# A change to a kernel

A Trainium2 kernel in raw Bass. Each change is traced through the code before it is run; then its result is given, and at the end why.

## The inputs

From the reference program:

~~~python
D_MODEL = 1024
BATCH = 1
SEQ = 1024
DEPTH = 1
RET_HEADS = 4
RET_HD = 64
GDN_HEADS = 4
GDN_HD = 128
HG_HEADS = 4
HG_HD = 64
RET_W = RET_HEADS * RET_HD
GDN_W = GDN_HEADS * GDN_HD
HG_W = HG_HEADS * HG_HD
MIX_W = RET_W + GDN_W + HG_W
CHUNK = 64
CONV_W = 4
ROPE_BASE = 10000.0
N_GROUPS = 4
EXP_PER_GROUP = 8
N_EXPERTS = N_GROUPS * EXP_PER_GROUP
TOP_K = 2
D_EXPERT = 512
MOE_BLOCK = 256
EPS = 1e-6
_SPLITS = (RET_W,) * 4 + (GDN_W,) * 3 + (GDN_HEADS, GDN_HEADS, GDN_W) + (HG_W,) * 4
IN_W = sum(_SPLITS)
_SPLIT_IDX = tuple(int(v) for v in np.cumsum(_SPLITS)[:-1])
kernel_name = 'hybrid_ret_gdn_hgrn2_hmoe'
_drawn_inputs = setup_inputs
def setup_inputs(seed: int = 0) -> dict:
    key = jax.random.key(seed)
    ks = jax.random.split(key, 20)
    f32 = jnp.float32
    def nrm(k, shape, scale):
        return jax.random.normal(k, shape, f32) * scale
    return {
        'x': nrm(ks[0], (BATCH, SEQ, D_MODEL), 1.0),
        'w_in': nrm(ks[1], (DEPTH, D_MODEL, IN_W), D_MODEL ** -0.5),
        'w_out': nrm(ks[2], (DEPTH, MIX_W, D_MODEL), MIX_W ** -0.5),
        'gdn_conv': nrm(ks[3], (DEPTH, CONV_W, 3 * GDN_W), CONV_W ** -0.5),
        'gdn_a_log': jnp.log(jax.random.uniform(ks[4], (DEPTH, GDN_HEADS), f32, 1.0, 16.0)),
        'gdn_dt_bias': nrm(ks[5], (DEPTH, GDN_HEADS), 0.5) - 2.0,
        'ret_norm': 1.0 + nrm(ks[6], (DEPTH, RET_W), 0.02),
        'gdn_norm': 1.0 + nrm(ks[7], (DEPTH, GDN_HD), 0.02),
        'hgrn_norm': 1.0 + nrm(ks[8], (DEPTH, HG_W), 0.02),
        'hgrn_lower_bounds': nrm(ks[9], (DEPTH, HG_W), 0.5),
        'attn_norm': 1.0 + nrm(ks[10], (DEPTH, D_MODEL), 0.02),
        'ffn_norm': 1.0 + nrm(ks[11], (DEPTH, D_MODEL), 0.02),
        'router_group': nrm(ks[12], (DEPTH, D_MODEL, N_GROUPS), D_MODEL ** -0.5),
        'router_expert': nrm(ks[13], (DEPTH, D_MODEL, N_EXPERTS), D_MODEL ** -0.5),
        'w_gate': nrm(ks[14], (DEPTH, N_EXPERTS, D_MODEL, D_EXPERT), D_MODEL ** -0.5),
        'w_up': nrm(ks[15], (DEPTH, N_EXPERTS, D_MODEL, D_EXPERT), D_MODEL ** -0.5),
        'w_down': nrm(ks[16], (DEPTH, N_EXPERTS, D_EXPERT, D_MODEL), D_EXPERT ** -0.5),
        'final_norm': 1.0 + nrm(ks[17], (D_MODEL,), 0.02),
    }
def setup_inputs(seed=0):
    import zlib
    import numpy as np
    out = dict(_drawn_inputs(seed))
    spreads = {}
    factors = {'ret_norm': 16.064,
     'gdn_norm': 13.272,
     'hgrn_norm': 18.575,
     'final_norm': 8.275,
     'ffn_norm': 4.179}
    for name, (base, spread) in spreads.items():
        noise = np.random.default_rng([zlib.crc32(name.encode()), seed]).standard_normal(out[name].shape)
        drawn = base * np.exp(spread * noise) if base else spread * noise
        out[name] = jnp.asarray(drawn.astype(out[name].dtype))
    for name, factor in factors.items():
        out[name] = (out[name] * factor).astype(out[name].dtype)
    return out
~~~

## The kernel

This version passes the check below. Parts that the changes do not touch are left out, as marked.

~~~python
from contextlib import ExitStack
import numpy as np
import concourse.bass as bass
from concourse import mybir
F32 = mybir.dt.float32
I32 = mybir.dt.int32
ALU = mybir.AluOpType
ACT = mybir.ActivationFunctionType
AX = mybir.AxisListType
P = 128
SEQ = 1024
DM = 1024
NT = SEQ // P
KD = DM // P
# ... lines 15 to 18 left out
GROUPS = ((1024, 384), (1408, 384), (1792, 384), (2176, 384), (3080, 512), (0, 512), (2560, 260), (2820, 260),
          (512, 512), (3592, 512))
NG = len(GROUPS)
# ... lines 22 to 30 stand in the diff
RSQRT_MAGIC = float(0x5F3759DF)
RET_GAMMA = [1.0 - 2.0 ** (-5.0 - h) for h in range(4)]
def const_layout():
    at, off = {}, 0
# ... lines 35 to 42 stand in the diff
EARLY = 128 + 8 + 8 + 8 + 48 + 8 + 2 + 288
def host_consts(given):
    at, n = const_layout()
    c = np.zeros((P, n), np.float32)
    def put(name, a):
        o, w = at[name]
        c[:, o:o + w] = np.asarray(a, np.float32).reshape(P, w)
# ... lines 50 to 71 left out
    lev = np.zeros((P, 8, P))
    for l in range(LEVELS):
        m = 2 ** l
        lev[:, l] = (p // (2 * m) == f // (2 * m)) & (p % (2 * m) < m) & (f % (2 * m) >= m)
    lev[:, 7] = p == f
    put("lev", lev)
# ... lines 78 to 86 stand in the diff
    put("g2", columns(given["ffn_norm"][0]))
    put("gm", np.concatenate([columns(given["ret_norm"][0])] + [columns(given["gdn_norm"][0])] * 4
                             + [columns(given["hgrn_norm"][0])], axis=1))
    put("conv", np.concatenate([columns(given["gdn_conv"][0, j]) for j in range(4)], axis=1))
# ... lines 91 to 100 left out
def bc(ap, n):
    return ap.unsqueeze(ap.ndim).to_broadcast(list(ap.shape) + [n])
def heads(ap, n):
    return ap.unsqueeze(1).to_broadcast([ap.shape[0], n, ap.shape[1]])
def build(nc, a, out, hn_d, h_d, y_d):
    ctx = ExitStack()
    with ctx:
        def sb(name, shape, dt=F32):
            return ctx.enter_context(nc.sbuf_tensor(name, shape, dt))
        sems = {}
        def sem(name):
            if name not in sems:
                sems[name] = ctx.enter_context(nc.semaphore(name))
            return sems[name]
        C_AT, C_N = const_layout()
        cst = sb("cst", [P, C_N])
        def cn(name):
            o, w = C_AT[name]
            return cst[:, o:o + w]
        ident = cn("ident")
        g1c, g2c, gmc, abrow, lbc = cn("g1"), cn("g2"), cn("gm"), cn("ab"), cn("lb")
# ... lines 122 to 131 left out
        used = [0]
        def part(n):
            o = used[0]
            used[0] += n
            assert used[0] <= BIG_N, used[0]
            return big[:, o:o + n]
        def three(ap, x, y):
            return ap.rearrange("p (a b) -> p a b", a=x, b=y)
# ... lines 140 to 156 left out
        S = three(part(512), 4, P)
# ... lines 158 to 170 left out
        mT = three(hE[:, 0:1024], KD, P)
        mix_used = used[0]
# ... lines 173 to 213 stand in the diff
        ssx, mx, rx, tx_ = [sc[:, 160 + NT * k:160 + NT * (k + 1)] for k in range(4)]
        dax, dae, dl, gcol, beta, gc, eG, eGL, ekd, bG, dxx = [sc[:, 8 + 4 * k:12 + 4 * k] for k in range(11)]
# ... lines 216 to 220 left out
        negA, lbv, oml = lbw[:, 0:2, :].rearrange("p a b -> p (a b)"), lbw[:, 2, :], lbw[:, 3, :]
        lbt = sb("lbt", [P, 4, 2])
# ... lines 223 to 229 stand in the diff
               "hn_stored": 32, "UT": LEVELS, "Z": LEVELS - 1, "Zs": LEVELS - 1, "dU": LEVELS - 1,
               "dT": LEVELS - 2, "tconv": 3, "cb_in": 3, "cy": 3, "cexp": 3, "cs": 3, "hKQ": 4, "tm": 2,
# ... lines 232 to 255 left out
        def _(sp):
            sp.dma_start(xin[:, :], x_view[0]).then_inc(sem("x0_loaded"), 16)
            sp.dma_start(cst[:, 0:EARLY], a["consts"][:, 0:EARLY]).then_inc(sem("early_loaded"), 16)
            def load_w(t, n, first=False):
                c0, w = GROUPS[n]
                for half in range(2):
                    if not (first and n < 2):
                        sp.wait_ge(sem("unit_used"), at("unit_used", t, 2 * n + half - 3))
# ... lines 264 to 270 left out
            def load_w_out(k0):
                sp.wait_ge(sem("x_sq"), 2)
# ... lines 273 to 277 left out
            sp.dma_start(cst[:, EARLY:], a["consts"][:, EARLY:]).then_inc(sem("consts_loaded"), 16)
            for n in range(2, NG):
                load_w(0, n)
                for t in ((1,), (2,), (3,), (4,), (5, 6), (7,), (), ())[n - 2]:
                    sp.dma_start(x_all[:, t, :], x_view[t]).then_inc(sem(f"x_all_loaded{t // 6}"), 16)
# ... lines 283 to 289 left out
            sp.wait_ge(sem("unit_used"), 2 * NG * NT)
            first_expert()
            sp.wait_ge(sem("wo"), NT)
            sp.dma_start(wexp[0][2], a["w_down"][0, 0].rearrange("(k p) n -> p k n", p=P)) \
                .then_inc(sem("down_loaded0"), 16)
            def load_matrix(m, par, e):
                name, rows = (("w_gate", "gu_loaded"), ("w_up", "gu_loaded"), ("w_down", "down_loaded"))[m]
                sp.dma_start(wexp[par][m], a[name][0, e].rearrange("(k p) n -> p k n", p=P)) \
# ... lines 298 to 304 stand in the diff
                load_matrix(2, par, e)
            sp.wait_ge(sem("blk_ready"), 1)
            pairs = sp.value_load(blki[0:1, NB_MAX:NB_MAX + 1], min_val=NB_MIN // 2, max_val=NB_MAX // 2)
            second = sp.value_load(blki[0:1, 1:2], min_val=0, max_val=NE - 1)
            sp.wait_ge(sem("idx_seen"), 2)
# ... lines 310 to 314 left out
            sp.wait_ge(sem("slots_ready"), 1)
# ... lines 316 to 324 stand in the diff
            t_ = nc.tensor
            E = Engine(pe, "pe_chain", 0)
            def transposes(bank, blocks, name):
# ... lines 328 to 340 left out
            def project(t, n, nxt, k0, k1):
                c0, w = GROUPS[n]
# ... lines 343 to 364 left out
            def mixer(i, nxt):
# ... lines 366 to 389 left out
                t_.matmul(ps[5][:, 0:4], cn("tri"), gcol, start=True, stop=True).then_inc(sem("Gsum"), 1)
# ... lines 391 to 426 left out
                for l in range(1, LEVELS):
                    E.wait("UT", i, l)
                    each_head(0, A, U, "Z")
                    if l <= 4:
# ... lines 431 to 436 left out
                        for q in range(2):
                            rows = slice(64 * q, 64 * q + 64)
                            for m in range(2):
                                lev = 2 * (l - 1) + m
# ... lines 441 to 515 left out
            pe.wait_ge(sem("picked"), 1)
# ... lines 517 to 561 stand in the diff
                gate_up(2 * q - 1, q - 1, 1)
                x_block(2 * q, q, 0)
                pe.wait_ge(sem("y0_ready"), 2 * q - 1)
                pe.wait_ge(sem("y1_ready"), 2 * q - 1)
# ... lines 566 to 569 left out
                pe.wait_ge(sem("y0_ready"), 2 * q)
                pe.wait_ge(sem("y1_ready"), 2 * q)
# ... lines 572 to 574 left out
            pe.wait_ge(sem("y0_ready"), last_pair * 2 + 1)
            pe.wait_ge(sem("y1_ready"), last_pair * 2 + 1)
            down(last_pair * 2, last_pair, 0)
            h_block(last_pair * 2 + 1)
            pe.wait_ge(sem("y0_ready"), last_pair * 2 + 2)
            pe.wait_ge(sem("y1_ready"), last_pair * 2 + 2)
            down(last_pair * 2 + 1, last_pair, 1)
        @block.scalar
        def _(act):
            s = nc.scalar
            E = Engine(act, "act_chain", ACT_LINKS)
            def copy_group(t, n):
                c0, w = GROUPS[n]
                E.wait("unit_used", t, 2 * n + 2)
                s.activation(pj[:, c0:c0 + w], ps[6 + n % 2][:, 0:w], ACT.Copy).then_inc(sem("proj_copied"), 1)
            def mixer(i, nxt):
# ... lines 591 to 594 left out
                for k in range(3):
                    E.wait("tconv", i, k + 1)
                    s.activation(cb[:, 4 * k:4 * k + 4, 3:131], b4(k), ACT.Copy).then_inc(sem("cb_in"), 1)
# ... lines 598 to 600 left out
                s.activation(hr, ps[3][:, :], ACT.Copy).then_inc(sem("hraw"), 1)
                E.wait("tr", i)
                s.activation(rqT, b4(4), ACT.Copy).then_inc(sem("rqT"), 1)
# ... lines 604 to 608 left out
                s.activation(gt[:, 768:1024], pj[:, C_HG:C_HG + 256], ACT.Tanh, scale=0.5).then_inc(sem("gexp"), 1)
# ... lines 610 to 612 left out
                def conv_tanh(part_):
                    E.wait("cy", i, part_ + 1)
                    c4 = slice(4 * part_, 4 * part_ + 4)
                    s.activation(ce12[:, c4, :], cy[:, c4, :], ACT.Tanh).then_inc(sem("cexp"), 1)
# ... lines 617 to 620 left out
                s.activation(ce[:, 0:1024], cy[:, 0:8, :], ACT.Square).then_inc(sem("csq"), 1)
# ... lines 622 to 630 left out
                s.activation(eGL, b4(0)[:, :, P - 1], ACT.Exp).then_inc(sem("gam"), 1)
                E.wait("rOU", i)
                s.activation(obuf[:, 0:256], ps[1][:, 0:256], ACT.Copy).then_inc(sem("r_out"), 1)
                group(3)
                E.wait("tkh", i)
                s.activation(khT, b4(3), ACT.Copy).then_inc(sem("khT"), 1)
# ... lines 637 to 647 left out
                s.activation(hkT, ps[3][:, 0:256], ACT.Copy).then_inc(sem("hkT"), 1)
                E.wait("hOU", i)
                s.activation(obuf[:, 768:1024], ps[1][:, 0:256], ACT.Copy, scale=0.5).then_inc(sem("h_out"), 1)
                E.wait("wT", i)
                s.activation(nwT, b4(0), ACT.Copy, scale=-1.0).then_inc(sem("nwT"), 1)
# ... lines 653 to 657 left out
                s.activation(vn, b4(4), ACT.Copy).then_inc(sem("vn"), 1)
                E.wait("od", i)
                s.activation(hQ[:, 0:1024], obuf, ACT.Square).then_inc(sem("o_sq"), 1)
                group(8)
                E.wait("h_ready", i)
                s.activation(hnb, hbuf[:, :], ACT.Square, accum_out=ss2).then_inc(sem("h_sq"), 1)
                group(9)
                E.wait("rt", i)
                s.activation(lg[:, i, :], ps[5][:, 32:68], ACT.Copy).then_inc(sem("logits"), 1)
            act.wait_ge(sem("x0_loaded"), 16)
            s.activation(x_junk, xin[:, :], ACT.Square, accum_out=ssx[:, 0:1]).then_inc(sem("x_sq"), 1)
# ... lines 669 to 685 left out
            mixer(NT - 1, False)
# ... lines 687 to 742 stand in the diff
            E = Engine(dve, "dve_chain", DVE_LINKS)
            link = E.link
            def tt(o, x, y, op):
                return v.tensor_tensor(o, x, y, op)
# ... lines 747 to 753 left out
            def seq(ins):
                chain[0] += 1
                ins.then_inc(sem("route_chain"), 1)
                dve.wait_ge(sem("route_chain"), chain[0])
            def pick(t0, t1):
# ... lines 759 to 767 left out
                elt, first, second, both = [x[:, at_, :] for x in (el, oh1, oh2, cnd)]
# ... lines 769 to 776 left out
                seq(v.scalar_tensor_tensor(elt, first, -BIG, elt, ALU.mult, ALU.add))
                seq(v.reduce_max(m2_[:, at_], elt, AX.X))
                first_of(second, elt, m2_[:, at_], NE)
# ... lines 780 to 786 stand in the diff
            def x_norm(t0, t1):
                link(v.tensor_scalar(mx[:, t0:t1], ssx[:, t0:t1], 1.0 / DM, EPS, ALU.mult, ALU.add))
                rsqrt(mx[:, t0:t1], rx[:, t0:t1], tx_[:, t0:t1])
# ... lines 790 to 793 left out
            def x_gain(t):
                E.wait("tx", t)
                tt(xnT[:, 0:4, :], b4(6), bc(g1c[:, 0:4], P), ALU.mult)
                tt(xnT[:, 4:8, :], b4(7), bc(g1c[:, 4:8], P), ALU.mult).then_inc(sem("xnT"), 1)
            def mixer(i, nxt, nxt2):
# ... lines 799 to 837 left out
                v.tensor_copy(gBr, bc(gcol, P)).then_inc(sem("gBr"), 1)
# ... lines 839 to 867 left out
                tt(khat, b4(3), bc(rqk[:, 4:8], P), ALU.mult).then_inc(sem("khat"), 1)
# ... lines 869 to 877 left out
                tt(Dg, Dg, heads(cn("pos_low"), 4), ALU.add).then_inc(sem("Dg"), 1)
                E.wait("vtok", i)
                tt(vb, b4(4), bc(beta, P), ALU.mult).then_inc(sem("vb"), 1)
                E.wait("hln", i)
                for j in range(2):
                    last = v.tensor_tensor_scan(hG[:, j, :], cn("ones"), he[:, j * P:(j + 1) * P], 0.0, ALU.mult,
                                                ALU.add)
# ... lines 885 to 896 left out
                tt(A, A, bc(beta, P), ALU.mult).then_inc(sem("A"), 1)
# ... lines 898 to 904 left out
                tt(U, U, heads(ident, 4), ALU.add).then_inc(sem("UT"), 1)
                E.wait("hexp", i)
                hE3, hQ3 = three(hE, LEVELS, 256), three(hQ, LEVELS, 256)
                def h_queries_keys(l):
                    lev = slice(2 * l - 2, min(2 * l, LEVELS))
# ... lines 910 to 914 left out
                    tt(hE3[:, lev, :], hE3[:, lev, :], heads(he[:, 256:512], n), ALU.mult).then_inc(sem("hKQ"), 1)
                h_queries_keys(1)
                for l in range(1, LEVELS):
                    E.wait("Z", i, l)
                    tt(Zs, b4(0), heads(cn("lev")[:, l * P:(l + 1) * P], 4), ALU.mult).then_inc(sem("Zs"), 1)
                    if l <= 3:
                        h_queries_keys(l + 1)
                    if l <= 4:
# ... lines 923 to 925 left out
                        lev = 2 * (l - 1)
# ... lines 927 to 960 left out
                tt(od, od, bc(sg4, P), ALU.mult).then_inc(sem("od"), 1)
# ... lines 962 to 978 left out
                tt(mT[:, 4:8, :], b4(2), bc(gmc[:, 4:8], P), ALU.mult).then_inc(sem("mT"), 1)
# ... lines 980 to 995 left out
                tt(mT[:, 4:8, :], b4(3), bc(g2c[:, 4:8], P), ALU.mult).then_inc(sem("h2T"), 1)
# ... lines 997 to 1028 left out
            v.engine_nop().then_inc(sem("r_shift"), 1)
            seq(tt(mrun[:, NT, :], mrun[:, NT - 1, :], cnd[:, NT - 1, :], ALU.add))
            v.engine_nop().then_inc(sem("picked"), 1)
# ... lines 1032 to 1035 left out
            seq(v.reciprocal(m1, m1))
            seq(tt(w12[:, 0, :], gm, m1, ALU.mult))
# ... lines 1038 to 1046 stand in the diff
            seq(v.tensor_scalar(base, base, float(BLK), None, ALU.mult))
            seq(tt(rk, ps[0][:, 0:256].rearrange("p (a b) -> p a b", a=NT), heads(base, NT), ALU.add))
            for k, oh in enumerate((oh1, oh2)):
                seq(tt(el, oh, rk, ALU.mult))
                seq(v.reduce_sum(dst[:, k, :], el, AX.X))
# ... lines 1052 to 1102 stand in the diff
                swiglu(2 * q - 1)
# ... lines 1104 to 1107 left out
                y_right(2 * q - 1, q - 1, 1)
            swiglu(last_pair * 2 + 1)
# ... lines 1110 to 1115 stand in the diff
                ins.then_inc(sem("comb_chain"), 1)
                dve.wait_ge(sem("comb_chain"), cc[0])
            def normed(t):
                dve.wait_ge(sem("c_sq"), t + 2)
# ... lines 1120 to 1142 stand in the diff
                    pool.wait_ge(sem("xsc"), i + 2)
                    pool.sem_inc(sem("pool_gate"), 1)
                    pool.dma_start(xin[:, :], x_view[i + 2]).then_inc(sem("x_loaded"), 16)
                E.wait("rot", i)
                pool.sem_inc(sem("pool_gate"), 1)
# ... lines 1148 to 1151 left out
                g.tensor_tensor(rqX, rqT[:, 0:2, :], three(cn("xi"), 2, P), ALU.mult).then_inc(sem("rqX"), 1)
                pool.wait_ge(sem("hbuf_free"), i + 1)
                pool.sem_inc(sem("pool_gate"), 1)
                pool.dma_start(hbuf[:, :], x_view[i]).then_inc(sem("xres_loaded"), 16)
                E.wait("gam", i)
                E.wait("khat", i)
# ... lines 1158 to 1164 stand in the diff
                E.wait("hn_ready", i)
                pool.sem_inc(sem("pool_gate"), 1)
                pool.dma_start(hn_v[i], hnb).then_inc(sem("hn_stored"), 16)
                E.wait("hn_stored", i)
                pool.sem_inc(sem("hbuf_free"), 1)
# ... lines 1170 to 1173 left out
            pool.sem_inc(sem("hbuf_free"), 1)
# ... lines 1175 to 1177 left out
                E.end()
            for i in range(NT - 2, NT):
# ... lines 1180 to 1215 stand in the diff
def kernel(**inputs):
# ... lines 1217 to 1225 left out
    for name, arr in given.items():
        arrays[f"in_{name}"] = arr
        aps[name] = nc.dram_tensor(f"in_{name}", arr.shape, _mybir.dt.from_np(arr.dtype), kind="ExternalInput").ap()
# ... lines 1229 to 1235 stand in the diff
~~~

## The check

Each version is built for the chip and then run in the instruction-level simulator with its race detector on. The run must end, and the outputs must be finite and agree with the reference within bounds. A version can fail by a data race, a semaphore race, a deadlock, NaN or inf, wrong values, a read of memory that it has not written, or a refusal by the build. The simulator fills memory that was never written with NaN and refuses most reads of bytes that still belong to an earlier tile. The race detector takes semaphore waits and drains, with what follows from them, as order. Queue order serves between TensorE's matmuls and transposes, except in the row-tile case below; on another engine it does not order a compute instruction's write after an earlier compute instruction's read, whatever the distance. It also counts as data races, when nothing orders them, two engines on one PSUM bank and 32-partition quadrant, reads included; two matmuls from different row tiles of one tiling mode into one bank and quadrant; and two Pool instructions in which different Q7 cores both read or both write the same 16 partitions, the cores being counted from each operand's start partition. A wait on an engine's compute instruction covers its earlier compute instructions. Most reads of SBUF or PSUM bytes last written under another tensor's name are refused, padding included.

## Change 1, to the kernel above

~~~diff
--- before.py
+++ after.py
@@ -22,9 +22,17 @@
 KH = 4
 NE, NGRP, EPG, DE = 32, 4, 8, 512
 KE = DE // P
-BLK = 128
-NB_MAX = 48
-NB_MIN = 16
+TG = 32
+CT = P // TG
+BLK = 96
+NG_B = BLK // TG
+HC = DE // CT
+YC = DM // CT
+NB_MAX = 54
+NB_MIN = 22
+N_GR = NB_MAX * NG_B
+GU = (2, 3, 7)
+N_CAP = 11
 EPS = 1e-6
 BIG = 1e30
 LEVELS = 7
@@ -35,8 +43,8 @@
     for name, n in (("ident", 128), ("g1", 8), ("g2", 8), ("gm", 8), ("conv", 48), ("ab", 8), ("lb", 2),
                     ("wr", 288), ("tri", 128), ("dmat", 512), ("xi", 256), ("zeta", 256), ("rdec", 2),
                     ("pair", 128), ("neg_up", 128), ("pos_low", 128), ("m0neg", 128), ("m0negT", 128),
-                    ("lev", 8 * 128), ("ones", 128), ("stri", 128), ("iota", 32), ("biota", NB_MAX), ("pcol", 1),
-                    ("c128", 8)):
+                    ("lev", 8 * 128), ("ones", 128), ("stri", 128), ("iota", 32), ("giota", N_GR), ("pcol", 1),
+                    ("c128", 8), ("caps", N_CAP), ("pmod", 128), ("jcol", 1), ("padcol", 1)):
         at[name] = (off, n)
         off += n
     return at, off
@@ -78,9 +86,13 @@
     put("m0negT", -lev[:, 0])
     put("m0neg", -lev[:, 0].T)
     put("iota", np.broadcast_to(np.arange(32) - 64, (P, 32)))
-    put("biota", np.broadcast_to(np.arange(NB_MAX), (P, NB_MAX)))
+    put("giota", np.broadcast_to(np.arange(N_GR), (P, N_GR)))
     put("pcol", np.arange(P))
-    put("c128", np.broadcast_to(np.arange(8) * BLK, (P, 8)))
+    put("c128", np.broadcast_to(np.arange(8) * P, (P, 8)))
+    put("caps", np.broadcast_to(np.arange(N_CAP) * BLK, (P, N_CAP)))
+    put("pmod", np.broadcast_to(np.arange(P) % TG, (P, P)))
+    put("jcol", np.arange(P) // TG - CT)
+    put("padcol", np.full(P, 4 * CT * SEQ))
     def columns(a):
         return np.asarray(a).reshape(-1, P).T
     put("g1", columns(given["attn_norm"][0]))
@@ -173,41 +185,48 @@
         x_all = wout.rearrange("p a b -> p (a b)").rearrange("p (t d) -> p t d", t=NT)
         x_junk = hE[:, 0:DM]
         used[0] = 0
-        wexp = [[three(part(4096), KD, DE), three(part(4096), KD, DE), three(part(4096), KE, DM)] for _ in range(2)]
-        xg = [part(DM) for _ in range(2)]
-        xT = three(part(DM), KD, P)
-        eg = part(DE)
-        hact = part(DE)
-        hT = three(part(DE), KE, P)
-        yo = [part(DM) for _ in range(2)]
+        wexp, wgu = [], []
+        for _ in range(2):
+            both = part(8192)
+            wgu.append(both.rearrange("p (m k n) -> p m k n", m=2, k=KD))
+            wexp.append([three(both[:, 0:4096], KD, DE), three(both[:, 4096:8192], KD, DE), three(part(4096), KE, DM)])
+        xg = [part(NG_B * YC) for _ in range(2)]
+        xT = three(part(KD * BLK), KD, BLK)
+        eg = three(part(NG_B * HC), NG_B, HC)
+        hact = three(part(NG_B * HC), NG_B, HC)
+        hT = three(part(NG_B * P), NG_B, P)
+        yo = [part(NG_B * YC) for _ in range(2)]
+        used[0] = 31232
         moe_used = used[0]
         el, oh1, oh2, cnd, rk = [three(part(256), NT, 32) for _ in range(5)]
         goh, gex = [three(part(NGRP * NT), NT, NGRP) for _ in range(2)]
         gm, m1, m2_, e2, ri = [part(NT) for _ in range(5)]
         cnt, nblk, incl, base = [part(NE) for _ in range(4)]
         cmp_ = part(NB_MAX * 32)
-        count_row = part(P)
         in_pos = three(part(2 * NT * P), 2 * NT, P)
-        in_blk = three(part(2 * NT * NB_MAX), 2 * NT, NB_MAX)
-        posi, blockn = [part(2 * NT).bitcast(I32) for _ in range(2)]
-        posf, blockf = [part(2 * NT) for _ in range(2)]
-        tokf = part(NT)
+        in_grp = three(part(2 * NT * N_GR), 2 * NT, N_GR)
+        in_wgt = three(part(2 * NT * N_GR), 2 * NT, N_GR)
+        posi, groupn = [part(2 * NT).bitcast(I32) for _ in range(2)]
+        posf, groupf, tokf = [part(2 * NT) for _ in range(3)]
+        padf, rowf = [part(N_GR) for _ in range(2)]
+        padi = part(N_GR).bitcast(I32)
+        used[0] = 42400
+        slots = part(N_GR).bitcast(I32)
+        wslot = part(N_GR)
+        w12, dst = [three(part(2 * NT), 2, NT) for _ in range(2)]
+        dsti = three(part(2 * NT).bitcast(I32), 2, NT)
+        blkt = part(NB_MAX + 2)
+        blki = part(NB_MAX + 2).bitcast(I32)
+        yrows = part(N_GR).bitcast(I32)
         used[0] = 0
-        cm_y1 = [part(DM) for _ in range(NT)]
-        cm_y2 = [part(DM) for _ in range(NT)]
+        cm_y = [part(2 * DM) for _ in range(NT)]
         assert used[0] <= 2 * 3 * 4096
         used[0] = moe_used
         cm_h = three(part(NT * DM), NT, DM)
         fgain = part(DM)
         mrun = sb("mrun", [P, NT + 1, 32])
-        w12 = sb("w12", [P, 2, NT])
-        dst = sb("dst", [P, 2, NT])
-        dsti = sb("dsti", [P, 2, NT], I32)
-        blkt = sb("blkt", [P, NB_MAX + 2])
-        blki = sb("blki", [P, NB_MAX + 2], I32)
-        slots = sb("slots", [P, NB_MAX], I32)
-        zrow = mrun[:, 0:NT, :].rearrange("p a b -> p (a b)")
-        idxs = [sb(f"idx{k}", [P, 1], I32) for k in range(2)]
+        idxs = [sb(f"idx{k}", [P, NG_B], I32) for k in range(2)]
+        ydst = [sb(f"ydst{k}", [P, NG_B], I32) for k in range(2)]
         ps = [ctx.enter_context(nc.psum_tensor(f"ps{k}", [P, 512], F32)) for k in range(8)]
         def b4(k):
             return ps[k][:, :].rearrange("p (a b) -> p a b", a=4)
@@ -223,7 +242,10 @@
         w_view = a["w_in"][0].rearrange("(k p) n -> p k n", p=P)
         x_view = a["x"][0].rearrange("(t p) d -> t p d", p=P)
         hn_v = hn_d.rearrange("(t p) d -> t p d", p=P)
-        h_v = h_d.rearrange("(t p) d -> t p d", p=P)
+        h_v = h_d[0:SEQ, :].rearrange("(t p) d -> t p d", p=P)
+        hn_q = hn_d.rearrange("t (j d) -> (t j) d", j=CT)
+        y_q = y_d.rearrange("t (j d) -> (t j) d", j=CT)
+        y_v = y_d.rearrange("(t p k) d -> t p (k d)", p=P, k=2)
         out_v = out[0].rearrange("(t p) d -> t p d", p=P)
         rot_v = a["rotary"].rearrange("(t p) d -> t p d", p=P)
         PER = {"unit_used": 2 * NG, "proj_copied": NG, "x_loaded": 16, "xres_loaded": 16, "rot_loaded": 16,
@@ -298,7 +320,7 @@
                     .then_inc(sem(f"{rows}{par}"), 16)
             def load_expert(b, par):
                 e = sp.value_load(blki[0:1, bass.ds(b, 1)], min_val=0, max_val=NE - 1)
-                sp.wait_ge(sem("gu_done"), b - 1)
+                sp.wait_ge(sem("gu_done"), NG_B * b - NG_B)
                 load_matrix(0, par, e)
                 load_matrix(1, par, e)
                 sp.wait_ge(sem("down_done"), b - 1)
@@ -316,9 +338,12 @@
             sp.wait_ge(sem("hn_stored"), 32 * NT)
             sp.dma_start(cm_h, h_d.rearrange("(t p) d -> p t d", p=P)).then_inc(sem("ch_loaded"), 16)
             sp.dma_start(fgain, a["final_norm"].partition_broadcast(P)).then_inc(sem("gain_loaded"), 16)
+            sp.wait_ge(sem("y_added"), 1)
+            for t in range(NT):
+                sp.dma_start(cm_y[t], y_v[t]).then_inc(sem(f"y_loaded{t}"), 16)
             for t in range(NT):
                 sp.wait_ge(sem("c_out"), t + 1)
-                sp.dma_start(out_v[t], cm_y1[t]).then_inc(sem("out_stored"), 16)
+                sp.dma_start(out_v[t], cm_y[t][:, 0:DM]).then_inc(sem("out_stored"), 16)
             sp.wait_ge(sem("out_stored"), 16 * NT)
         @block.tensor
         def _(pe):
@@ -517,45 +542,53 @@
             t_.matmul(ps[0][:, 0:256], cn("stri"), cnd, start=True, stop=False)
             t_.matmul(ps[0][:, 0:256], cn("ones"), mrun[:, 0:NT, :], start=False, stop=True)
             t_.matmul(ps[1][:, 0:32], cn("ones"), mrun[:, NT, :], start=True, stop=True).then_inc(sem("ranks"), 1)
-            for k in range(2 * NT):
-                if k % NT == 0:
-                    pe.wait_ge(sem("dst_ready"), k // NT + 1)
-                last = t_.matmul(ps[2][:, 0:NB_MAX], in_pos[:, k, :], in_blk[:, k, :], start=k == 0,
-                                 stop=k == 2 * NT - 1)
-            last.then_inc(sem("slots_summed"), 1)
+            for name, bank, rows, done in (("dst_ready", 2, in_grp, "slots_summed"), ("wgt_ready", 3, in_wgt, "weights_summed")):
+                for k in range(2 * NT):
+                    if k % NT == 0:
+                        pe.wait_ge(sem(name), k // NT + 1)
+                    last = t_.matmul(ps[bank][:, 0:N_GR], in_pos[:, k, :], rows[:, k, :], start=k == 0,
+                                     stop=k == 2 * NT - 1)
+                last.then_inc(sem(done), 1)
             pe.wait_ge(sem("blk_ready"), 1)
             pairs = pe.value_load(blki[0:1, NB_MAX:NB_MAX + 1], min_val=NB_MIN // 2, max_val=NB_MAX // 2)
             last_pair = pe.value_load(blki[0:1, NB_MAX + 1:NB_MAX + 2], min_val=NB_MIN // 2 - 1,
                                       max_val=NB_MAX // 2 - 1)
             def x_block(b, q, par):
-                pe.wait_ge(sem(f"tok_loaded{par}"), q * 16 + 16)
-                for k in range(KD):
+                pe.wait_ge(sem(f"tok_loaded{par}"), q * 16 * NG_B + 16 * NG_B)
+                for k in range(2 * NG_B):
                     last = t_.transpose(ps[k // 4][:, (k % 4) * P:(k % 4 + 1) * P], xg[par][:, k * P:(k + 1) * P],
                                         ident)
                 last.then_inc(sem("xt_done"), 1)
-            def gate_up(b, q, par):
+            def gate_up(b, q, par, first=False):
                 pe.wait_ge(sem("xT_ready"), b + 1)
+                if first:
+                    pe.wait_ge(sem("wslot_ready"), 1)
                 pe.wait_ge(sem(f"gu_loaded{par}"), q * 32 + 32)
-                for m, name in enumerate(("g_done", "gu_done")):
+                for t in range(NG_B):
                     for k in range(KD):
-                        last = t_.matmul(ps[2 + m][:, :], xT[:, k, :], wexp[par][m][:, k, :], start=k == 0,
-                                         stop=k == KD - 1)
-                    last.then_inc(sem(name), 1)
+                        for j in range(CT):
+                            last = t_.matmul(ps[GU[t]][TG * j:TG * (j + 1), 0:2 * HC],
+                                             xT[:, k, TG * t:TG * (t + 1)], wgu[par][:, :, k, HC * j:HC * (j + 1)],
+                                             start=k == 0, stop=k == KD - 1)
+                    last.then_inc(sem("gu_done"), 1)
             def h_block(b):
-                pe.wait_ge(sem("hact_ready"), b + 1)
-                for k in range(KE):
-                    last = t_.transpose(ps[4][:, k * P:(k + 1) * P], hact[:, k * P:(k + 1) * P], ident)
+                pe.wait_ge(sem("hact_ready"), NG_B * b + NG_B)
+                for t in range(NG_B):
+                    last = t_.transpose(ps[4][:, t * P:(t + 1) * P], hact[:, t, :], ident)
                 last.then_inc(sem("ht_done"), 1)
             def down(b, q, par):
                 pe.wait_ge(sem("hT_ready"), b + 1)
                 pe.wait_ge(sem(f"down_loaded{par}"), q * 16 + 16)
-                for n in range(2):
+                for t in range(NG_B):
+                    c0 = (t % 2) * YC
                     for k in range(KE):
-                        last = t_.matmul(ps[5 + n][:, :], hT[:, k, :], wexp[par][2][:, k, n * 512:(n + 1) * 512],
-                                         start=k == 0, stop=k == KE - 1)
+                        for j in range(CT):
+                            last = t_.matmul(ps[5 + t // 2][TG * j:TG * (j + 1), c0:c0 + YC],
+                                             hT[:, t, TG * k:TG * (k + 1)],
+                                             wexp[par][2][:, k, YC * j:YC * (j + 1)], start=k == 0, stop=k == KE - 1)
                 last.then_inc(sem("down_done"), 1)
             x_block(0, 0, 0)
-            gate_up(0, 0, 0)
+            gate_up(0, 0, 0, True)
             x_block(1, 0, 1)
             h_block(0)
             with pe.Fori(1, pairs) as q:
@@ -687,56 +720,42 @@
             act.wait_ge(sem("r_shift"), 1)
             s.activation(gex, gex, ACT.Exp)
             s.activation(e2, e2, ACT.Exp).then_inc(sem("r_exp"), 1)
-            act.wait_ge(sem("y_zeroed"), 16 * NT)
             act.wait_ge(sem("blk_ready"), 1)
             pairs = act.value_load(blki[0:1, NB_MAX:NB_MAX + 1], min_val=NB_MIN // 2, max_val=NB_MAX // 2)
             last_pair = act.value_load(blki[0:1, NB_MAX + 1:NB_MAX + 2], min_val=NB_MIN // 2 - 1,
                                       max_val=NB_MAX // 2 - 1)
-            act.sem_inc(sem("y_stored0"), 16)
-            act.sem_inc(sem("y_stored1"), 16)
+            act.sem_inc(sem("y_free0"), 1)
+            act.sem_inc(sem("y_free1"), 1)
             act.sem_inc(sem("y0_ready"), 1)
             act.sem_inc(sem("y1_ready"), 1)
             def silu_tanh(b):
-                act.wait_ge(sem("g_done"), b + 1)
-                s.activation(eg, ps[2][:, :], ACT.Tanh, scale=0.5).then_inc(sem("eg"), 1)
+                for t in range(NG_B):
+                    act.wait_ge(sem("gu_done"), NG_B * b + t + 1)
+                    s.activation(eg[:, t, :], ps[GU[t]][:, 0:HC], ACT.Tanh, scale=0.5).then_inc(sem("eg"), 1)
             def h_copy(b):
                 act.wait_ge(sem("ht_done"), b + 1)
-                s.activation(hT, b4(4), ACT.Copy).then_inc(sem("hT_ready"), 1)
+                s.activation(hT, three(ps[4][:, 0:NG_B * P], NG_B, P), ACT.Copy).then_inc(sem("hT_ready"), 1)
             def y_left(b, q, par):
                 act.wait_ge(sem("down_done"), b + 1)
-                act.wait_ge(sem(f"y_stored{par}"), q * 16 + 16)
+                act.wait_ge(sem(f"y_free{par}"), q + 1)
                 s.activation(yo[par][:, 0:512], ps[5][:, :], ACT.Copy).then_inc(sem("y0_ready"), 1)
-            def y_store(b, par):
-                act.wait_ge(sem("y0_ready"), b + 2)
-                act.wait_ge(sem("y1_ready"), b + 2)
-                act.dma_start(y_d[bass.ds(b * BLK, BLK), :], yo[par]).then_inc(sem(f"y_stored{par}"), 16)
             silu_tanh(0)
             h_copy(0)
             with act.Fori(1, pairs) as q:
                 silu_tanh(2 * q - 1)
                 y_left(2 * q - 2, q - 1, 0)
                 h_copy(2 * q - 1)
-                y_store(2 * q - 2, 0)
                 silu_tanh(2 * q)
                 y_left(2 * q - 1, q - 1, 1)
                 h_copy(2 * q)
-                y_store(2 * q - 1, 1)
             silu_tanh(last_pair * 2 + 1)
             y_left(last_pair * 2, last_pair, 0)
             h_copy(last_pair * 2 + 1)
-            y_store(last_pair * 2, 0)
             y_left(last_pair * 2 + 1, last_pair, 1)
-            y_store(last_pair * 2 + 1, 1)
-            def scaled(t):
-                act.wait_ge(sem("c_root"), t // 2 + 1)
-                for o in (t, t + 1):
-                    s.activation(cm_y2[o], cm_h[:, o, :], ACT.Copy, scale=rx[:, o:o + 1]).then_inc(sem("c_scaled"), 1)
             for t in range(NT):
                 act.wait_ge(sem("c_sum"), t + 1)
-                s.activation(cm_y1[t], cm_h[:, t, :], ACT.Square, accum_out=ssx[:, t:t + 1]).then_inc(sem("c_sq"), 1)
-                if t >= 3 and t % 2 == 1:
-                    scaled(t - 3)
-            scaled(NT - 2)
+                s.activation(cm_y[t][:, 0:DM], cm_h[:, t, :], ACT.Square, accum_out=ssx[:, t:t + 1]) \
+                    .then_inc(sem("c_sq"), 1)
         @block.vector
         def _(dve):
             v = nc.vector
@@ -780,7 +799,6 @@
                 seq(tt(e2[:, at_], m2_[:, at_], m1[:, at_], ALU.subtract))
                 seq(tt(both, first, second, ALU.add))
             def count_before():
-                dve.wait_ge(sem("y_zeroed"), 16 * NT)
                 seq(v.memset(mrun[:, 0, :], 0.0))
                 for t in range(NT - 1):
                     seq(tt(mrun[:, t + 1, :], mrun[:, t, :], cnd[:, t, :], ALU.add))
@@ -1038,9 +1056,9 @@
             seq(tt(w12[:, 1, :], w12[:, 0, :], e2, ALU.mult))
             dve.wait_ge(sem("ranks"), 1)
             seq(v.tensor_copy(cnt, ps[1][:, 0:32]))
-            c8 = cmp_[:, 0:256].rearrange("p (a b) -> p a b", a=32)
-            seq(tt(c8, bc(cnt, 8), heads(cn("c128"), 32), ALU.is_gt))
-            seq(v.reduce_sum(nblk, c8, AX.X))
+            caps = three(cmp_[:, 0:NE * N_CAP], NE, N_CAP)
+            seq(tt(caps, bc(cnt, N_CAP), heads(cn("caps"), NE), ALU.is_gt))
+            seq(v.reduce_sum(nblk, caps, AX.X))
             seq(v.tensor_scalar(nblk[:, 0:1], nblk[:, 0:1], 1.0, None, ALU.max))
             seq(v.tensor_tensor_scan(incl, cn("ones")[:, 0:32], nblk, 0.0, ALU.mult, ALU.add))
             seq(tt(base, incl, nblk, ALU.subtract))
@@ -1052,51 +1070,77 @@
             dsf = dst[:, :, :].rearrange("p a b -> p (a b)")
             seq(v.tensor_copy(dsti[:, :, :].rearrange("p a b -> p (a b)"), dsf))
             dsi = dsti[:, :, :].rearrange("p a b -> p (a b)")
-            v.tensor_scalar(posi, dsi, BLK - 1, None, ALU.bitwise_and)
-            seq(v.tensor_scalar(blockn, dsi, BLK.bit_length() - 1, None, ALU.logical_shift_right))
-            v.tensor_copy(blockf, blockn)
+            v.tensor_scalar(posi, dsi, TG - 1, None, ALU.bitwise_and)
+            seq(v.tensor_scalar(groupn, dsi, TG.bit_length() - 1, None, ALU.logical_shift_right))
+            v.tensor_copy(groupf, groupn)
+            seq(v.tensor_scalar(tokf[:, 0:NT], cn("c128"), cn("pcol"), 2.0, ALU.add, ALU.mult))
+            v.tensor_scalar(tokf[:, NT:], tokf[:, 0:NT], 2.0, None, ALU.add)
+            seq(v.tensor_scalar(tokf[:, 0:NT], tokf[:, 0:NT], 1.0, None, ALU.add))
             seq(v.tensor_copy(posf, posi))
-            v.tensor_scalar(tokf, cn("c128"), cn("pcol"), None, ALU.add)
-            v.tensor_scalar(posf, posf, 1.0, None, ALU.add)
-            seq(v.tensor_tensor_scan(count_row, cn("ones"), cn("ones"), 0.0, ALU.mult, ALU.add))
-            seq(tt(in_blk, heads(cn("biota"), 2 * NT), bc(blockf, NB_MAX), ALU.is_equal))
-            for k in range(2):
-                seq(tt(in_blk[:, k * NT:(k + 1) * NT, :], in_blk[:, k * NT:(k + 1) * NT, :], bc(tokf, NB_MAX),
-                       ALU.mult))
-            for k in range(2):
-                tt(in_pos[:, k * NT:(k + 1) * NT, :], heads(count_row, NT), bc(posf[:, k * NT:(k + 1) * NT], P),
-                   ALU.is_equal).then_inc(sem("dst_ready"), 1)
-            c48 = cmp_.rearrange("p (a b) -> p a b", a=NB_MAX)
-            seq(tt(c48, heads(incl, NB_MAX), bc(cn("biota"), NE), ALU.is_le))
-            seq(v.reduce_sum(blkt[:, 0:NB_MAX], c48, AX.X))
+            for k in range(2 * NT):
+                v.tensor_scalar(in_pos[:, k, :], cn("pmod"), posf[:, k:k + 1], None, ALU.is_equal)
+                last = v.tensor_scalar(in_grp[:, k, :], cn("giota"), groupf[:, k:k + 1], tokf[:, k:k + 1],
+                                       ALU.is_equal, ALU.mult)
+                if k % NT == NT - 1:
+                    last.then_inc(sem("dst_ready"), 1)
+            biota = cn("giota")[:, 0:NB_MAX]
+            c54 = cmp_.rearrange("p (a b) -> p a b", a=NB_MAX)
+            seq(tt(c54, heads(incl, NB_MAX), bc(biota, NE), ALU.is_le))
+            seq(v.reduce_sum(blkt[:, 0:NB_MAX], c54, AX.X))
             seq(v.tensor_scalar(blkt[:, 0:NB_MAX], blkt[:, 0:NB_MAX], float(NE - 1), None, ALU.min))
-            seq(v.tensor_scalar(cmp_[:, 0:NB_MAX // 2], cn("biota")[:, 0:NB_MAX // 2], 2.0, incl[:, NE - 1:NE],
+            seq(v.tensor_scalar(cmp_[:, 0:NB_MAX // 2], biota[:, 0:NB_MAX // 2], 2.0, incl[:, NE - 1:NE],
                                 ALU.mult, ALU.is_lt))
             seq(v.reduce_sum(blkt[:, NB_MAX:NB_MAX + 1], cmp_[:, 0:NB_MAX // 2], AX.X))
             seq(v.tensor_scalar(blkt[:, NB_MAX + 1:NB_MAX + 2], blkt[:, NB_MAX:NB_MAX + 1], -1.0, None, ALU.add))
             v.tensor_copy(blki[:, :], blkt[:, :]).then_inc(sem("blk_ready"), 1)
             dve.wait_ge(sem("slots_summed"), 1)
-            v.tensor_copy(slots[:, :], ps[2][:, 0:NB_MAX]).then_inc(sem("slots_ready"), 1)
+            rows = ps[2][:, 0:N_GR]
+            seq(v.tensor_scalar(padf, rows, 0.0, cn("padcol"), ALU.is_equal, ALU.mult))
+            seq(v.scalar_tensor_tensor(rowf, rows, float(CT), padf, ALU.mult, ALU.add))
+            seq(v.tensor_scalar(rowf, rowf, cn("jcol"), None, ALU.add))
+            seq(v.tensor_copy(yrows[:, :], rowf))
+            seq(v.tensor_scalar(slots[:, :], yrows[:, :], 3, None, ALU.logical_shift_right))
+            seq(v.tensor_scalar(slots[:, :], slots[:, :], 2, None, ALU.logical_shift_left))
+            seq(v.tensor_scalar(padi, yrows[:, :], 3, None, ALU.bitwise_and))
+            v.tensor_tensor(slots[:, :], slots[:, :], padi, ALU.bitwise_or).then_inc(sem("slots_ready"), 1)
+            wsc = w12[:, :, :].rearrange("p a b -> p (a b)")
+            for k in range(2 * NT):
+                last = v.tensor_scalar(in_wgt[:, k, :], cn("giota"), groupf[:, k:k + 1], wsc[:, k:k + 1], ALU.is_equal,
+                                       ALU.mult)
+                if k % NT == NT - 1:
+                    last.then_inc(sem("wgt_ready"), 1)
             dve.wait_ge(sem("blk_ready"), 1)
             pairs = dve.value_load(blki[0:1, NB_MAX:NB_MAX + 1], min_val=NB_MIN // 2, max_val=NB_MAX // 2)
             last_pair = dve.value_load(blki[0:1, NB_MAX + 1:NB_MAX + 2], min_val=NB_MIN // 2 - 1,
                                       max_val=NB_MAX // 2 - 1)
             def x_gain2(b):
                 dve.wait_ge(sem("xt_done"), b + 1)
-                tt(xT[:, 0:4, :], b4(0), bc(g2c[:, 0:4], P), ALU.mult)
-                tt(xT[:, 4:8, :], b4(1), bc(g2c[:, 4:8], P), ALU.mult).then_inc(sem("xT_ready"), 1)
+                gains = bc(g2c.rearrange("p (j c) -> p c j", c=2), TG)
+                for t in range(NG_B):
+                    c0 = (t % 2) * 2 * P
+                    last = tt(xT[:, :, TG * t:TG * (t + 1)].rearrange("p (j c) n -> p c j n", c=2),
+                              ps[t // 2][:, c0:c0 + 2 * P].rearrange("p (c j n) -> p c j n", c=2, j=CT), gains, ALU.mult)
+                last.then_inc(sem("xT_ready"), 1)
             def swiglu(b):
-                dve.wait_ge(sem("eg"), b + 1)
-                v.scalar_tensor_tensor(eg, eg, 1.0, ps[2][:, :], ALU.add, ALU.mult).then_inc(sem("swiglu_step"), 1)
-                dve.wait_ge(sem("swiglu_step"), b + 1)
-                dve.wait_ge(sem("gu_done"), b + 1)
-                v.scalar_tensor_tensor(hact, eg, 0.5, ps[3][:, :], ALU.mult, ALU.mult) \
-                    .then_inc(sem("hact_ready"), 1)
+                for t in range(NG_B):
+                    bank = ps[GU[t]]
+                    dve.wait_ge(sem("eg"), NG_B * b + t + 1)
+                    v.scalar_tensor_tensor(eg[:, t, :], eg[:, t, :], 1.0, bank[:, 0:HC], ALU.add, ALU.mult) \
+                        .then_inc(sem("swiglu_step"), 1)
+                    dve.wait_ge(sem("swiglu_step"), NG_B * b + t + 1)
+                    v.scalar_tensor_tensor(hact[:, t, :], eg[:, t, :], wslot[:, bass.ds(b * NG_B + t, 1)],
+                                           bank[:, HC:2 * HC], ALU.mult, ALU.mult) \
+                        .then_inc(sem("hact_ready"), 1)
             def y_right(b, q, par):
                 dve.wait_ge(sem("down_done"), b + 1)
-                dve.wait_ge(sem(f"y_stored{par}"), q * 16 + 16)
-                v.tensor_copy(yo[par][:, 512:1024], ps[6][:, :]).then_inc(sem("y1_ready"), 1)
+                dve.wait_ge(sem(f"y_free{par}"), q + 1)
+                v.tensor_copy(yo[par][:, 512:], ps[6][:, 0:YC]).then_inc(sem("y1_ready"), 1)
+            v.memset(xg[0], 0.0)
+            v.memset(xg[1], 0.0).then_inc(sem("x_cleared"), 1)
             x_gain2(0)
+            dve.wait_ge(sem("weights_summed"), 1)
+            seq(v.tensor_scalar(wslot[:, :], ps[3][:, 0:N_GR], 0.5, None, ALU.mult))
+            v.engine_nop().then_inc(sem("wslot_ready"), 1)
             swiglu(0)
             x_gain2(1)
             with dve.Fori(1, pairs) as q:
@@ -1110,6 +1154,7 @@
             y_right(last_pair * 2, last_pair, 0)
             y_right(last_pair * 2 + 1, last_pair, 1)
             dve.wait_ge(sem("ch_loaded"), 16)
+            dve.wait_ge(sem("gain_loaded"), 16)
             cc = [0]
             def cseq(ins):
                 cc[0] += 1
@@ -1120,23 +1165,20 @@
                 two = slice(t, t + 2)
                 cseq(v.tensor_scalar(mx[:, two], ssx[:, two], 1.0 / DM, EPS, ALU.mult, ALU.add))
                 rsqrt(mx[:, two], rx[:, two], tx_[:, two], cseq)
-                v.engine_nop().then_inc(sem("c_root"), 1)
+                for o in (t, t + 1):
+                    v.scalar_tensor_tensor(cm_y[o][:, 0:DM], cm_h[:, o, :], rx[:, o:o + 1], fgain, ALU.mult, ALU.mult) \
+                        .then_inc(sem("c_out"), 1)
             for t in range(NT):
-                dve.wait_ge(sem(f"rows_loaded{t}"), 32)
+                dve.wait_ge(sem(f"y_loaded{t}"), 16)
                 hrow = cm_h[:, t, :]
-                cseq(v.scalar_tensor_tensor(hrow, cm_y1[t], w12[:, 0, t:t + 1], hrow, ALU.mult, ALU.add))
-                v.scalar_tensor_tensor(hrow, cm_y2[t], w12[:, 1, t:t + 1], hrow, ALU.mult, ALU.add) \
-                    .then_inc(sem("c_sum"), 1)
+                cseq(tt(hrow, hrow, cm_y[t][:, 0:DM], ALU.add))
+                tt(hrow, hrow, cm_y[t][:, DM:2 * DM], ALU.add).then_inc(sem("c_sum"), 1)
                 if t >= 2 and t % 2 == 0:
                     normed(t - 2)
             normed(NT - 2)
         @block.gpsimd
         def _(pool):
             g = nc.gpsimd
-            g.memset(zrow, 0.0).then_inc(sem("zeros"), 1)
-            pool.wait_ge(sem("zeros"), 1)
-            spare = y_d[NB_MIN * BLK:, :].rearrange("(p a) (h c) -> p (a h) c", p=P, c=256)
-            rows = spare.shape[1] // NT
             E = Engine(pool, "pool_chain", 1)
             def mixer(i, nxt, nxt2):
                 if nxt2:
@@ -1158,7 +1200,6 @@
                 g.tensor_tensor(kdec, khat, bc(ekd, P), ALU.mult)
                 E.link(g.tensor_tensor(bG, beta, eG, ALU.mult))
                 g.tensor_tensor(kb, khat, bc(bG, P), ALU.mult).then_inc(sem("keys"), 1)
-                pool.dma_start(spare[:, bass.ds(i * rows, rows), :], heads(zrow, rows)).then_inc(sem("y_zeroed"), 16)
                 E.wait("h_ready", i)
                 pool.sem_inc(sem("pool_gate"), 1)
                 pool.dma_start(h_v[i], hbuf[:, :]).then_inc(sem("hn_stored"), 16)
@@ -1180,36 +1221,50 @@
                 E.start(i)
                 mixer(i, i < NT - 1, False)
                 E.end()
-            pool.wait_ge(sem("y_zeroed"), 16 * NT)
+            pool.wait_ge(sem("x_cleared"), 1)
             pool.wait_ge(sem("slots_ready"), 1)
             pool.wait_ge(sem("hn_stored"), 32 * NT)
             def gather(b, par, first):
                 if not first:
                     pool.wait_ge(sem("xt_done"), b - 1)
-                g.tensor_copy(idxs[par][:, :], slots[:, bass.ds(b, 1)]).then_inc(sem("idx_ready"), 1)
+                g.tensor_copy(idxs[par][:, :], slots[:, bass.ds(b * NG_B, NG_B)]).then_inc(sem("idx_ready"), 1)
                 pool.wait_ge(sem("idx_ready"), b + 1)
                 pool.sem_inc(sem("idx_seen"), 1)
-                g.indirect_dma_start(xg[par], None, hn_d, bass.IndirectOffsetOnAxis(ap=idxs[par][:, :], axis=0)) \
-                    .then_inc(sem(f"tok_loaded{par}"), 16)
+                for t in range(NG_B):
+                    g.indirect_dma_start(xg[par][:, t * YC:(t + 1) * YC], None, hn_q,
+                                         bass.IndirectOffsetOnAxis(ap=idxs[par][:, t:t + 1], axis=0),
+                                         bounds_check=CT * SEQ - 1, oob_is_err=False).then_inc(sem(f"tok_loaded{par}"), 16)
+            def add_rows(b, q, par):
+                pool.wait_ge(sem("y0_ready"), b + 2)
+                pool.wait_ge(sem("y1_ready"), b + 2)
+                g.tensor_copy(ydst[par][:, :], yrows[:, bass.ds(b * NG_B, NG_B)]).then_inc(sem("ydst_ready"), 1)
+                pool.wait_ge(sem("ydst_ready"), b + 1)
+                pool.sem_inc(sem("pool_gate"), 1)
+                for t in range(NG_B):
+                    g.indirect_dma_start(y_q, bass.IndirectOffsetOnAxis(ap=ydst[par][:, t:t + 1], axis=0),
+                                         yo[par][:, t * YC:(t + 1) * YC], None, bounds_check=2 * CT * SEQ - 1,
+                                         oob_is_err=False).then_inc(sem(f"y_sent{par}"), 16)
+            def rows_added(q, par):
+                pool.wait_ge(sem(f"y_sent{par}"), q * 16 * NG_B + 16 * NG_B)
+                pool.sem_inc(sem(f"y_free{par}"), 1)
             gather(0, 0, True)
             gather(1, 1, True)
             pool.wait_ge(sem("blk_ready"), 1)
             pairs = pool.value_load(blki[0:1, NB_MAX:NB_MAX + 1], min_val=NB_MIN // 2, max_val=NB_MAX // 2)
+            last_pair = pool.value_load(blki[0:1, NB_MAX + 1:NB_MAX + 2], min_val=NB_MIN // 2 - 1,
+                                        max_val=NB_MAX // 2 - 1)
             with pool.Fori(1, pairs) as q:
                 gather(2 * q, 0, False)
+                add_rows(2 * q - 2, q - 1, 0)
                 gather(2 * q + 1, 1, False)
-            pool.wait_ge(sem("y_stored0"), pairs * 16 + 16)
-            pool.wait_ge(sem("y_stored1"), pairs * 16 + 16)
-            pool.sem_inc(sem("idx_seen"), 1)
-            for t in range(NT):
-                for k, rows in enumerate((cm_y1, cm_y2)):
-                    g.indirect_dma_start(rows[t], None, y_d,
-                                         bass.IndirectOffsetOnAxis(ap=dsti[:, k, t:t + 1], axis=0)) \
-                        .then_inc(sem(f"rows_loaded{t}"), 16)
-            pool.wait_ge(sem("gain_loaded"), 16)
-            for t in range(NT):
-                pool.wait_ge(sem("c_scaled"), t + 1)
-                g.tensor_tensor(cm_y1[t], cm_y2[t], fgain, ALU.mult).then_inc(sem("c_out"), 1)
+                rows_added(q - 1, 0)
+                add_rows(2 * q - 1, q - 1, 1)
+                rows_added(q - 1, 1)
+            add_rows(last_pair * 2, last_pair, 0)
+            rows_added(last_pair, 0)
+            add_rows(last_pair * 2 + 1, last_pair, 1)
+            rows_added(last_pair, 1)
+            pool.sem_inc(sem("y_added"), 1)
 IN_NAMES = ("x", "w_in", "w_out", "gdn_conv", "gdn_a_log", "gdn_dt_bias", "ret_norm", "gdn_norm", "hgrn_norm",
             "hgrn_lower_bounds", "attn_norm", "ffn_norm", "router_group", "router_expert", "w_gate", "w_up", "w_down",
             "final_norm")
@@ -1229,7 +1284,7 @@
     out = nc.dram_tensor("out_0", (1, SEQ, DM), F32, kind="ExternalOutput").ap()
     hn_d = nc.dram_tensor("hn_rows", (SEQ, DM), F32, kind="Internal").ap()
     h_d = nc.dram_tensor("h_rows", (SEQ, DM), F32, kind="Internal").ap()
-    y_d = nc.dram_tensor("y_rows", (NB_MAX * BLK, DM), F32, kind="Internal").ap()
+    y_d = nc.dram_tensor("y_rows", (2 * SEQ, DM), F32, kind="Internal").ap()
     build(nc, aps, out, hn_d, h_d, y_d)
     r = _run(nc, [arrays], core_ids=[0])
     return r.results[0]["out_0"]
~~~

### Trace

1. The diff, hunk by hunk.
   - Constants: `BLK` 96, `TG` 32, `CT` 4, `N_GR` 162, `GU` banks 2, 3, 7. The const columns gain `giota`, `caps`, `pmod`, `jcol` and `padcol`.
   - `big` layout: new `wgu` view, smaller `xg`/`xT`/`eg`/`hact`/`hT`/`yo`, routing scratch from 31232, persistent routing tensors from 42400, `cm_y`.
   - Views `hn_q`, `y_q`, `y_v`; `y_d` becomes 2*SEQ rows.
   - SP: `gu_done` scaled by 3; `y_added`, then the `y_loaded` loads.
   - PE: sums into ps[2] and ps[3]; column-tiled `gate_up` and `down`.
   - ACT: tanh per group; y stores, `scaled` and the `y_zeroed` wait removed.
   - DVE: routing arithmetic with `tokf`, `in_grp`, `in_wgt`, `slots`, `yrows`, `wslot`; swiglu per group; combine.
   - Pool: zeroing removed; three gathers and three scatters per block, with bounds checks.

2. Space in `big`. The working buffers start at 24576: `xg` 1536, `xT` 768, `eg`/`hact`/`hT` 384 each and `yo` 1536, ending at 29568, below 31232. The scratch runs 1280, 64, 40, 128 and 1728 to 34472; `in_pos` to 36520, `in_grp` to 39112, `in_wgt` to 41704, the small ones to 42270. That is under 42400. The persistent tensors end at 43046. `cm_h` and `fgain` reach 40448, clear of 42400.

3. Do `cm_h` and `fgain` overwrite `in_wgt` (39112 to 41704) while PE still reads it? SP waits `slots_ready`, which DVE raises before it writes `in_wgt`. The expert loads come earlier on SP, and `load_expert` waits `gu_done` at `NG_B * b - NG_B`; for any b of 2 or more that is at least 3, which PE reaches only after its weight sums. The loop lines are left out, so this leans on those waits.

4. Index values. `tokf` should hold 2*tok+1 for k=0 and 2*tok+2 for k=1. Then `rowf = 4*rows + pad + j - 4` is 8*tok+4k+j. `slots` is `(yrows>>3)<<2 | (yrows&3)` = 4*tok+j, the right quarter row. A pad gives 16380+j: the scatter bound is 8191 and the gather bound 4095 (its slot is 8188+j), so both skip it. Pad weights sum to zero, and `xg` was cleared before `x_cleared`. Numbers close.

5. x layout. Partition 32j+pos gathers quarter j, so transpose block k=2t+c yields feature (2j+c)*128+p. `x_gain2` reorders `(j c)` against `(c j n)` in bank t//2 at offset (t%2)*256, which matches `k // 4` and `(k % 4) * P`. Last trip t=2: bank 1, columns 0:256. Agrees.

6. `gate_up` writes quadrant j of ps[2], ps[3], ps[7] with [gate 128 | up 128]. Each quadrant opens its own group at k=0. The Trainium skill's PSUM page states that the zero region is the bank times the quadrants written, so interleaving j is safe. All use full K=128, so there are no different row tiles. In `down`, t=0 and t=1 share ps[5] but run one after the other; clearing bits leaves t=0's finished data. Outputs start at 0/32/64/96. Closed.

7. Does `gate_up(0)` overwrite ps[3] before `wslot` is read from it? `wslot_ready` is waited with `first`, after the `seq` on the read. ps[2] is read by `padf` and `rowf`, both sequenced before `slots_ready`, hence before the first gather and `x_block(0)`. Closed.

8. Same-engine ordering in the new DVE routing code, one instruction at a time. `seq` attaches an increment of `route_chain` and waits for it; an instruction without it leaves the next one unheld.
   - `v.tensor_scalar(posi, dsi, ...)` then the sequenced `groupn`: the later wait covers both. Both only read `dsi`.
   - `v.tensor_copy(groupf, groupn)` then `seq(v.tensor_scalar(tokf[:, 0:NT], cn("c128"), cn("pcol"), 2.0, ...))`: separate bytes.
   - `v.tensor_scalar(tokf[:, NT:], tokf[:, 0:NT], 2.0, None, ALU.add)`: reads columns 0:8, writes 8:16, no `seq`.
   - `seq(v.tensor_scalar(tokf[:, 0:NT], tokf[:, 0:NT], 1.0, None, ALU.add))`: writes columns 0:8.

   Is the read of 0:8 by the third finished before the write by the fourth? The fourth's `seq` wait comes after the fourth has been issued, so it cannot hold it back. The wait just before covers the producer of `tokf[:, 0:NT]` and the instructions before it, not the third's read. No wait or drain stands between the two.

9. Could anything else order that pair? Both are on the Vector queue, and the check does not take that queue as ordering a write after an earlier read, whatever the distance. The Trainium skill's Vector page also says its per-op DRAIN is a start-to-start gap and no data-visibility fence, though the case measured there is a read after a write. The columns are the same 8 floats on all 128 partitions, so the overlap is exact. The code is straight-line and runs once in every run. The suspicion stands: an unordered write after read on `tokf`.

10. Remaining DVE places. `in_pos` and `in_grp` read `posf`, `groupf` and `tokf` after the sequenced `posf` copy, which covers them. `slots`, `padi`, `yrows` and `rowf` are sequenced. In `swiglu`, `eg` is rewritten in place and then read after `swiglu_step` = 3b+t+1; ACT's next `eg` write needs a later `gu_done`, which follows `xT_ready` issued after that swiglu. Closed.

11. Semaphores. `y_free` starts at 1 and gains one per `rows_added`, so `q + 1` is met: q=0 needs 1, q=1 needs 2 after the first `rows_added`. `y_sent` rises by 48 per block and only the full 48 is waited. `y0_ready` at b+2 counts the seed of 1. The extra `idx_seen` increment is removed; SP's printed wait is for 2, which two gathers give, while lines 310 to 314 are left out. No cycle is visible.

12. Combine. All 2048 rows of `y_d` are written, since each token and k has one slot, before `y_added`. Each `cm_y[t]` load has its own semaphore, and ACT's junk write to `cm_y[t][:, 0:DM]` follows `c_sum`. `normed` waits `c_sq` before overwriting it. Closed.

13. Weighing: values, layout and bank use trace through. The one fault met on every schedule is the unsequenced read of `tokf[:, 0:NT]` followed directly by its in-place increment. The omitted `idx_seen` lines are only an uncertainty. The forecast is that the race detector refuses this version at that pair.

Verdict before the run: it fails with a data race (chance of passing: 13 in 100).

### Result

The version passed the check. It also gave the right result on a Trainium2 chip.

## Why change 1 passed

A near version failed with a data race:

~~~text
PsumBankConflict: PSUM bank conflict (core 0): Activation READ(ps2) and the earlier PE WRITE(ps2) both use PSUM bank 2, partitions 0-31, and nothing orders them: the earlier instruction is PE instruction #2730 and engine Activation is only synchronized with PE instructions through #2721.
Prior Instruction I-1399 :  PE Matmult out=[dt.float32@ps2_set+256:[[512, 32], [1, 256]]] in=[dt.float32@big_set+1024:[[45400, 128], [4096, 2], [1, 128]], dt.float32@big_set+26336:[[45400, 128], [1, 32]]] start_tensor_calc=False stop_tensor_calc=False tile_size=(128, 32) tile_position=(0, 0) 
[cut]
~~~

From that version to this one (the hunks that bear on the fault; 2 others are left out):

~~~diff
--- before.py
+++ after.py
@@ -32,4 +32,5 @@
 NB_MIN = 22
 N_GR = NB_MAX * NG_B
+GU = (2, 3, 7)
 N_CAP = 11
 EPS = 1e-6
@@ -565,8 +566,7 @@
                 pe.wait_ge(sem(f"gu_loaded{par}"), q * 32 + 32)
                 for t in range(NG_B):
-                    c0 = (t % 2) * 2 * HC
                     for k in range(KD):
                         for j in range(CT):
-                            last = t_.matmul(ps[2 + t // 2][TG * j:TG * (j + 1), c0:c0 + 2 * HC],
+                            last = t_.matmul(ps[GU[t]][TG * j:TG * (j + 1), 0:2 * HC],
                                              xT[:, k, TG * t:TG * (t + 1)], wgu[par][:, :, k, HC * j:HC * (j + 1)],
                                              start=k == 0, stop=k == KD - 1)
@@ -732,6 +732,5 @@
                 for t in range(NG_B):
                     act.wait_ge(sem("gu_done"), NG_B * b + t + 1)
-                    c0 = (t % 2) * 2 * HC
-                    s.activation(eg[:, t, :], ps[2 + t // 2][:, c0:c0 + HC], ACT.Tanh, scale=0.5).then_inc(sem("eg"), 1)
+                    s.activation(eg[:, t, :], ps[GU[t]][:, 0:HC], ACT.Tanh, scale=0.5).then_inc(sem("eg"), 1)
             def h_copy(b):
                 act.wait_ge(sem("ht_done"), b + 1)
@@ -1124,11 +1124,11 @@
             def swiglu(b):
                 for t in range(NG_B):
-                    c0, bank = (t % 2) * 2 * HC, ps[2 + t // 2]
+                    bank = ps[GU[t]]
                     dve.wait_ge(sem("eg"), NG_B * b + t + 1)
-                    v.scalar_tensor_tensor(eg[:, t, :], eg[:, t, :], 1.0, bank[:, c0:c0 + HC], ALU.add, ALU.mult) \
+                    v.scalar_tensor_tensor(eg[:, t, :], eg[:, t, :], 1.0, bank[:, 0:HC], ALU.add, ALU.mult) \
                         .then_inc(sem("swiglu_step"), 1)
                     dve.wait_ge(sem("swiglu_step"), NG_B * b + t + 1)
                     v.scalar_tensor_tensor(hact[:, t, :], eg[:, t, :], wslot[:, bass.ds(b * NG_B + t, 1)],
-                                           bank[:, c0 + HC:c0 + 2 * HC], ALU.mult, ALU.mult) \
+                                           bank[:, HC:2 * HC], ALU.mult, ALU.mult) \
                         .then_inc(sem("hact_ready"), 1)
             def y_right(b, q, par):
~~~

The easiest place to break was PE filling one group's `gate_up` bank while ACT and DVE read another's. PE raises `gu_done` after each t and goes on at once; `silu_tanh` starts at `NG_B * b + t + 1`, so ACT reads group 0 while PE writes group 1. `ps[GU[t]]` with `GU = (2, 3, 7)` gives each t its own bank.

The near version used `ps[2 + t // 2]`, so t=0 and t=1 shared bank 2. Its message fits: PE writes ps2 at `+256` (t=1's `c0` is 256), partitions 0-31, while Activation reads ps2 and is synchronized only through PE #2721, not #2730. Disjoint columns do not help. The check's bank-and-quadrant rule decides, and the Trainium skill's PSUM page states the same hazard for the chip.

Reuse by the next block is held too. `gate_up` waits `xT_ready` at b + 1, and DVE issues `x_gain2(b)` after `swiglu(b - 1)`, which had waited for `eg`. That covers both readers. The order is printed for b = 1; the `x_gain2` lines inside the loop are left out.

The banks of `down` stay shared by t=0 and t=1, but `down_done` rises only after the last matmul, so no reader starts early.

The forecast's `tokf` pair was accepted. Why the detector accepts it is not shown.

The trace in hindsight. Steps 8 and 9 went wrong as a forecast: `v.tensor_scalar(tokf[:, NT:], tokf[:, 0:NT], 2.0, None, ALU.add)` followed by the in-place `seq(v.tensor_scalar(tokf[:, 0:NT], ...))`. The bytes and the missing wait were read correctly, and the check's wording does not count queue order there. The run nevertheless reported nothing, and the result disagrees with that wording as applied. No printed line shows why. The near version's listed differences leave this pair alone, and it was stopped only at the later ps2 access.

Step 13's "met on every schedule", and its forecast that the detector refuses this version at that pair, were therefore too strong. The chip result covers the runs made, not every schedule.

Step 6 checked zero regions, row tiles and start partitions. It never set the `gu_done` increment per t against ACT's read. `GU[t]` in `gate_up`, `silu_tanh` and `swiglu` would have shown that place closed.

To carry over. When a PE stage is split into groups that signal one by one, check that no later group writes the bank and quadrant an earlier group's reader is using. An unsequenced in-place write over exactly the columns that the instruction before it read, on one Vector queue, as on `tokf` here, should not be forecast as a certain report.
